# PEER expert phase: last gate batch kept on chip, unit loads moved to the sync queue, gate quads re-paced, product ring shortened and relocated

A Trainium2 kernel in raw Bass, reviewed for correctness before it was run.

## The reference

~~~python
import jax, jax.numpy as jnp
from jax import lax
import numpy as np
D_MODEL = 1024
BATCH = 1
SEQ = 512
DEPTH = 2
EPS = 1e-6
MLSTM_HEADS = 4
MLSTM_HEAD_DIM = 128
MLSTM_WIDTH = MLSTM_HEADS * MLSTM_HEAD_DIM
MLSTM_CHUNK = 128
CONV_GROUPS = 4
CONV_CH = D_MODEL // 2
CONV_K = 3
IN0_WIDTH = 4 * MLSTM_WIDTH + 2 * MLSTM_HEADS + 3 * CONV_CH
MIX0_WIDTH = MLSTM_WIDTH + CONV_CH
SB_HEADS = 16
SB_HEAD_DIM = D_MODEL // SB_HEADS
SB_BLOCK = 128
PEER_HEADS = 8
PEER_NKEYS = 128
PEER_EXPERTS = PEER_NKEYS * PEER_NKEYS
PEER_QDIM = 256
PEER_HALF = PEER_QDIM // 2
PEER_TOPK = 16
PEER_TOKEN_BLOCK = 128
kernel_name = "hybrid_mlstm_conv_stickbreak_peer"
def rmsnorm(x, g):
    xf = x.astype(jnp.float32)
    y = xf * lax.rsqrt(jnp.mean(xf * xf, axis=-1, keepdims=True) + EPS)
    return (y * g.astype(jnp.float32)).astype(x.dtype)
def ada_params(c, w, b):
    mod = jnp.einsum("bd,de->be", jax.nn.silu(c), w) + b
    return jnp.split(mod, 6, axis=-1)
def modulate(x, g, shift, scale):
    return rmsnorm(x, g) * (1 + scale[:, None, :]) + shift[:, None, :]
def mlstm_chunkwise(q, k, v, i_pre, f_pre):
    B, H, S, dh = q.shape
    L = MLSTM_CHUNK
    NC = S // L
    f32 = jnp.float32
    qc = (q.astype(f32) * dh ** -0.5).reshape(B, H, NC, L, dh)
    kc = k.astype(f32).reshape(B, H, NC, L, dh)
    vc = v.astype(f32).reshape(B, H, NC, L, dh)
    log_f = jax.nn.log_sigmoid(f_pre.astype(f32)).reshape(B, H, NC, L)
    log_i = i_pre.astype(f32).reshape(B, H, NC, L)
    b = jnp.cumsum(log_f, axis=-1)
    g_chunk = b[..., -1]
    a = g_chunk[..., None] - b + log_i
    def step(carry, inp):
        s_, n_, m_ = carry
        k_, v_, a_, g_ = inp
        m_new = jnp.maximum(g_ + m_, jnp.max(a_, axis=-1))
        decay = jnp.exp(g_ + m_ - m_new)
        w = jnp.exp(a_ - m_new[..., None])
        s_new = decay[..., None, None] * s_ + jnp.einsum("bhl,bhld,bhle->bhde", w, k_, v_)
        n_new = decay[..., None] * n_ + jnp.einsum("bhl,bhld->bhd", w, k_)
        return (s_new, n_new, m_new), (s_, n_, m_)
    init = (jnp.zeros((B, H, dh, dh), f32), jnp.zeros((B, H, dh), f32), jnp.zeros((B, H), f32))
    xs = (jnp.moveaxis(kc, 2, 0), jnp.moveaxis(vc, 2, 0), jnp.moveaxis(a, 2, 0), jnp.moveaxis(g_chunk, 2, 0))
    _, (s_prev, n_prev, m_prev) = lax.scan(step, init, xs)
    s_prev = jnp.moveaxis(s_prev, 0, 2)
    n_prev = jnp.moveaxis(n_prev, 0, 2)
    m_prev = jnp.moveaxis(m_prev, 0, 2)
    causal = jnp.tril(jnp.ones((L, L), dtype=bool))
    log_d = jnp.where(causal, b[..., :, None] - b[..., None, :] + log_i[..., None, :], -jnp.inf)
    inter_log = b + m_prev[..., None]
    m_t = jnp.maximum(inter_log, jnp.max(log_d, axis=-1))
    qk = jnp.einsum("bhcld,bhcsd->bhcls", qc, kc) * jnp.exp(log_d - m_t[..., None])
    inter_w = jnp.exp(inter_log - m_t)
    num = jnp.einsum("bhcls,bhcsd->bhcld", qk, vc) + inter_w[..., None] * jnp.einsum("bhcld,bhcde->bhcle", qc, s_prev)
    den = jnp.sum(qk, axis=-1) + inter_w * jnp.einsum("bhcld,bhcd->bhcl", qc, n_prev)
    h = num / jnp.maximum(jnp.abs(den), jnp.exp(-m_t))[..., None]
    return h.reshape(B, H, S, dh).astype(q.dtype)
def mlstm_conv_mixer(h, w_in, b_igate, b_fgate, conv_w, mlstm_norm, w_out):
    B, S, _ = h.shape
    W, Hn, dh = MLSTM_WIDTH, MLSTM_HEADS, MLSTM_HEAD_DIM
    proj = jnp.einsum("bsd,de->bse", h, w_in)
    cuts = [W, 2 * W, 3 * W, 4 * W, 4 * W + Hn, 4 * W + 2 * Hn,
            4 * W + 2 * Hn + CONV_CH, 4 * W + 2 * Hn + 2 * CONV_CH]
    q, k, v, o, gi, gf, cb, cc, ch = jnp.split(proj, cuts, axis=-1)
    def heads(t):
        return t.reshape(B, S, Hn, dh).transpose(0, 2, 1, 3)
    hm = mlstm_chunkwise(heads(q), heads(k), heads(v),
                         (gi + b_igate).transpose(0, 2, 1), (gf + b_fgate).transpose(0, 2, 1))
    hm = rmsnorm(hm.transpose(0, 2, 1, 3), mlstm_norm.reshape(Hn, dh))
    hm = hm.reshape(B, S, W) * jax.nn.sigmoid(o)
    u = cc * ch
    conv = lax.conv_general_dilated(u, conv_w[:, None, :], window_strides=(1,),
                                    padding=[(CONV_K - 1, 0)],
                                    dimension_numbers=("NWC", "WIO", "NWC"),
                                    feature_group_count=CONV_CH)
    hc = cb * conv
    return jnp.einsum("bse,ed->bsd", jnp.concatenate([hm, hc], axis=-1), w_out)
def stick_breaking_mixer(h, w_qkv, q_norm, k_norm, w_out):
    B, S, _ = h.shape
    f32 = jnp.float32
    qkv = jnp.einsum("bsd,de->bse", h, w_qkv).reshape(B, S, 3, SB_HEADS, SB_HEAD_DIM)
    q = rmsnorm(qkv[:, :, 0], q_norm).astype(f32).transpose(0, 2, 1, 3)
    k = rmsnorm(qkv[:, :, 1], k_norm).astype(f32).transpose(0, 2, 1, 3)
    v = qkv[:, :, 2].astype(f32).transpose(0, 2, 1, 3)
    scale = SB_HEAD_DIM ** -0.5
    outs = []
    for blk in range(S // SB_BLOCK):
        q0 = blk * SB_BLOCK
        kend = q0 + SB_BLOCK
        z = jnp.einsum("bhtd,bhsd->bhts", q[:, :, q0:kend], k[:, :, :kend]) * scale
        strict = jnp.arange(kend)[None, :] < (q0 + jnp.arange(SB_BLOCK))[:, None]
        log_1mb = jnp.where(strict, jax.nn.log_sigmoid(-z), 0.0)
        between = lax.cumsum(log_1mb, axis=3, reverse=True) - log_1mb
        att = jnp.where(strict, jnp.exp(jax.nn.log_sigmoid(z) + between), 0.0)
        outs.append(jnp.einsum("bhts,bhsd->bhtd", att, v[:, :, :kend]))
    o = jnp.concatenate(outs, axis=2).transpose(0, 2, 1, 3).reshape(B, S, D_MODEL).astype(h.dtype)
    return jnp.einsum("bse,ed->bsd", o, w_out)
def peer_ffn(h, w_query, sub_keys1, sub_keys2, expert_u, expert_v):
    B, S, D = h.shape
    K = PEER_TOPK
    q = jnp.einsum("bsd,de->bse", h, w_query).reshape(B, S, PEER_HEADS, 2, PEER_HALF)
    s1 = jnp.einsum("bshd,nd->bshn", q[..., 0, :], sub_keys1)
    s2 = jnp.einsum("bshd,nd->bshn", q[..., 1, :], sub_keys2)
    v1, i1 = lax.top_k(s1, K)
    v2, i2 = lax.top_k(s2, K)
    cand = (v1[..., :, None] + v2[..., None, :]).reshape(B, S, PEER_HEADS, K * K)
    top_v, top_i = lax.top_k(cand, K)
    e1 = jnp.take_along_axis(i1, top_i // K, axis=-1)
    e2 = jnp.take_along_axis(i2, top_i % K, axis=-1)
    expert = e1 * PEER_NKEYS + e2
    gate = jax.nn.softmax(top_v.astype(jnp.float32), axis=-1).astype(h.dtype)
    nb = (B * S) // PEER_TOKEN_BLOCK
    xb = h.reshape(nb, PEER_TOKEN_BLOCK, D)
    eb = expert.reshape(nb, PEER_TOKEN_BLOCK, PEER_HEADS, K)
    gb = gate.reshape(nb, PEER_TOKEN_BLOCK, PEER_HEADS, K)
    def block(args):
        xt, et, gt = args
        act = jax.nn.gelu(jnp.einsum("td,thkd->thk", xt, expert_u[et]), approximate=False) * gt
        return jnp.einsum("thk,thkd->td", act, expert_v[et])
    return lax.map(block, (xb, eb, gb)).reshape(B, S, D)
def setup_inputs(seed: int = 0) -> dict:
    key = jax.random.key(seed)
    ks = iter(jax.random.split(key, 40))
    nrm = lambda shape, s: jax.random.normal(next(ks), shape, jnp.float32) * s
    gain = lambda n: 1.0 + 0.02 * jax.random.normal(next(ks), (n,), jnp.float32)
    D = D_MODEL
    inp = {}
    inp["x"] = nrm((BATCH, SEQ, D), 1.0)
    inp["c"] = nrm((BATCH, D), 1.0)
    inp["l0_ada_w"] = nrm((D, 6 * D), 0.2 * D ** -0.5)
    inp["l0_ada_b"] = nrm((6 * D,), 0.01)
    inp["l0_norm_mix"] = gain(D)
    inp["l0_w_in"] = nrm((D, IN0_WIDTH), D ** -0.5)
    inp["l0_b_igate"] = nrm((MLSTM_HEADS,), 0.5)
    inp["l0_b_fgate"] = jnp.linspace(3.0, 6.0, MLSTM_HEADS, dtype=jnp.float32) + nrm((MLSTM_HEADS,), 0.1)
    inp["l0_conv_w"] = nrm((CONV_K, CONV_CH), CONV_K ** -0.5)
    inp["l0_mlstm_norm"] = gain(MLSTM_WIDTH)
    inp["l0_w_out"] = nrm((MIX0_WIDTH, D), MIX0_WIDTH ** -0.5)
    inp["l0_norm_ffn"] = gain(D)
    inp["l0_peer_wq"] = nrm((D, PEER_HEADS * PEER_QDIM), D ** -0.5)
    inp["l0_peer_k1"] = nrm((PEER_NKEYS, PEER_HALF), PEER_HALF ** -0.5)
    inp["l0_peer_k2"] = nrm((PEER_NKEYS, PEER_HALF), PEER_HALF ** -0.5)
    inp["l0_peer_u"] = nrm((PEER_EXPERTS, D), D ** -0.5)
    inp["l0_peer_v"] = nrm((PEER_EXPERTS, D), PEER_HEADS ** -0.5)
    inp["l1_ada_w"] = nrm((D, 6 * D), 0.2 * D ** -0.5)
    inp["l1_ada_b"] = nrm((6 * D,), 0.01)
    inp["l1_norm_mix"] = gain(D)
    inp["l1_w_qkv"] = nrm((D, 3 * D), D ** -0.5)
    inp["l1_q_norm"] = gain(SB_HEAD_DIM)
    inp["l1_k_norm"] = gain(SB_HEAD_DIM)
    inp["l1_w_out"] = nrm((D, D), D ** -0.5)
    inp["l1_norm_ffn"] = gain(D)
    inp["l1_peer_wq"] = nrm((D, PEER_HEADS * PEER_QDIM), D ** -0.5)
    inp["l1_peer_k1"] = nrm((PEER_NKEYS, PEER_HALF), PEER_HALF ** -0.5)
    inp["l1_peer_k2"] = nrm((PEER_NKEYS, PEER_HALF), PEER_HALF ** -0.5)
    inp["l1_peer_u"] = nrm((PEER_EXPERTS, D), D ** -0.5)
    inp["l1_peer_v"] = nrm((PEER_EXPERTS, D), PEER_HEADS ** -0.5)
    return inp
def reference(x, c,
              l0_ada_w, l0_ada_b, l0_norm_mix, l0_w_in, l0_b_igate, l0_b_fgate, l0_conv_w,
              l0_mlstm_norm, l0_w_out, l0_norm_ffn, l0_peer_wq, l0_peer_k1, l0_peer_k2,
              l0_peer_u, l0_peer_v,
              l1_ada_w, l1_ada_b, l1_norm_mix, l1_w_qkv, l1_q_norm, l1_k_norm, l1_w_out,
              l1_norm_ffn, l1_peer_wq, l1_peer_k1, l1_peer_k2, l1_peer_u, l1_peer_v):
    layers = [
        dict(ada_w=l0_ada_w, ada_b=l0_ada_b, norm_mix=l0_norm_mix, norm_ffn=l0_norm_ffn,
             peer=(l0_peer_wq, l0_peer_k1, l0_peer_k2, l0_peer_u, l0_peer_v),
             mix=(l0_w_in, l0_b_igate, l0_b_fgate, l0_conv_w, l0_mlstm_norm, l0_w_out)),
        dict(ada_w=l1_ada_w, ada_b=l1_ada_b, norm_mix=l1_norm_mix, norm_ffn=l1_norm_ffn,
             peer=(l1_peer_wq, l1_peer_k1, l1_peer_k2, l1_peer_u, l1_peer_v),
             mix=(l1_w_qkv, l1_q_norm, l1_k_norm, l1_w_out)),
    ]
    for layer in range(DEPTH):
        p = layers[layer]
        sh1, sc1, g1, sh2, sc2, g2 = ada_params(c, p["ada_w"], p["ada_b"])
        h = modulate(x, p["norm_mix"], sh1, sc1)
        if layer % 2 == 0:
            y = mlstm_conv_mixer(h, *p["mix"])
        else:
            y = stick_breaking_mixer(h, *p["mix"])
        x = x + (1 + g1)[:, None, :] * y
        h = modulate(x, p["norm_ffn"], sh2, sc2)
        x = x + (1 + g2)[:, None, :] * peer_ffn(h, *p["peer"])
    return x
_drawn_inputs = setup_inputs
def setup_inputs(seed=0):
    import zlib
    import numpy as np
    out = dict(_drawn_inputs(seed))
    spreads = {}
    factors = {'l0_b_igate': 43.312,
     'l0_mlstm_norm': 2.868,
     'l1_ada_b': 2.75,
     'l1_norm_mix': 3.281,
     'l1_q_norm': 6.577,
     'l1_k_norm': 6.454,
     'l1_norm_ffn': 10.156}
    for name, (base, spread) in spreads.items():
        noise = np.random.default_rng([zlib.crc32(name.encode()), seed]).standard_normal(out[name].shape)
        drawn = base * np.exp(spread * noise) if base else spread * noise
        out[name] = __import__('jax').numpy.asarray(drawn.astype(out[name].dtype))
    for name, factor in factors.items():
        out[name] = (out[name] * factor).astype(out[name].dtype)
    return out
~~~

## The kernel before

This version passed the check below.

Parts that the change does not touch are left out, as marked.

~~~python
from contextlib import ExitStack
import concourse.bass as bass
from concourse import mybir
F32 = mybir.dt.float32
F32R = mybir.dt.float32r
BF16 = mybir.dt.bfloat16
U32 = mybir.dt.uint32
ALU = mybir.AluOpType
ACT = mybir.ActivationFunctionType
AX_X = mybir.AxisListType.X
ds = bass.ds
P = 128
SEQ = 512
D = 1024
DC = D // P
EPS = 1e-6
CH = SEQ // P
HEADS = 4
SB_HEADS = 16
HD = D // SB_HEADS
PH = 8
TOPK = 16
NKEYS = 128
V_AHEAD = 3
KEPT = 4
A_RING = 8
UNIT = 4
U_EARLY = 26
QUAD = 4
FETCHED = P
DENSE_T = SEQ - FETCHED
DENSE_C = DENSE_T // P
PICKS = PH * TOPK
U_ROWS, V_ROWS = 4, 4
QUADS = DENSE_T // QUAD
QUAD_FROM = U_EARLY * DC + 12
LOW_AHEAD = 2
BATCH = 48
PIECES = 4
NBATCH = DENSE_T // BATCH
BATCH_QUADS = BATCH // QUAD
def quad_step(q):
    return QUAD_FROM + 15 * q // 2
U_GATED = quad_step(QUADS - 1) // DC + 1
FIRST_UNIT_AT = U_GATED + 4
ROWS_FROM = U_EARLY + 1
Z_HALF = 96
def rows_of(n):
    if n < ROWS_FROM:
        return range(0)
    return range(min(PICKS, 5 * (n - ROWS_FROM) // 4), min(PICKS, 5 * (n - ROWS_FROM + 1) // 4))
U_DOTS = max(rows_of(n).stop for n in range(U_EARLY, NKEYS))
Z_AT = PICKS - U_DOTS + 2
LOWEST = -3.0e38
PAIRS = ((0, 1, 16), (1, 3, 8), (3, 7, 4), (7, 15, 2), (15, 16, 1))
N_PAIRS = sum((end - first) * w for first, end, w in PAIRS)
PAIR_FROM = [sum((min(a, end) - min(a, first)) * w for first, end, w in PAIRS) for a in range(TOPK)]
MASKED = -1.0e30
HEADS_FROM = 13
ADA_FROM = 6
NO_SIGN = 0x7FFFFFFF
N_IN = 29
N_OUT = DC
N_WQ = 2 * PH
N_DENSE = 2 * NKEYS
N_QKV = 3 * DC
IN0 = 0
OUT0 = IN0 + N_IN
WQ0 = OUT0 + N_OUT
DENSE0 = WQ0 + N_WQ
QKV1 = DENSE0 + N_DENSE
OUT1 = QKV1 + N_QKV
WQ1 = OUT1 + N_OUT
DENSE1 = WQ1 + N_WQ
N_TILES = DENSE1 + N_DENSE
WQ = (WQ0, WQ1)
DENSE = (DENSE0, DENSE1)
OUTP = (OUT0, OUT1)
RING = 4
LEAD = 3
ADA = 6 * DC
def evacuators():
    dense = "a" * NKEYS + "n" * (NKEYS - DC) + "d" * DC
    layer = "d" * N_OUT + "a" * N_WQ + dense
    return "a" * N_IN + layer + "a" * N_QKV + layer
COUNTS = {"scores": N_WQ, "sc": N_WQ, "ranked": N_WQ, "gate_arg": 1, "gate_exp": 1, "ex": 3, "ex_tp": 3,
          "exT": 5, "hot": QUADS, "one": QUADS, "one_lo": QUADS, "gate_lo": 1, "g_mm": QUADS, "g_hi": QUADS, "g_out": QUADS, "stored0": 16 * PIECES * ((NBATCH + 1) // 2), "stored1": 16 * PIECES * (NBATCH // 2), "picked": 2,
          "h_rows": 1, "h_copied": 1, "v_row": 16 * PICKS // V_ROWS, "dotted": PICKS, "z_gel": 2,
          "added": PICKS, "acc": DENSE_C - 1, "y_rows": 2 * DENSE_C, "turned": DC,
          "gel_stored": 16 * (NKEYS // 4 - 1), "unit0": 16 * NKEYS // UNIT - 16, "unit1": 16 * NKEYS // UNIT, "product": NKEYS, "a_hi": NKEYS,
          "acted": NKEYS}
NORMS = ("n0", "f0", "n1", "f1")
NORM_COUNTS = {"sq": DC, "acc": DC, "sum": 1, "var": 1, "std": 1, "diag": 2, "rstd": 1, "y": DC, "hi": DC, "lo": DC}
SHIFT = {"n0": (0, 0), "f0": (0, 3 * DC), "n1": (1, 0), "f1": (1, 3 * DC)}
def counted(layer):
    return {name: n * layer for name, n in COUNTS.items()}
def normed(tag, name):
    return NORMS.index(tag) * NORM_COUNTS[name]
OUT_DOTS, V_DOTS, QKV_DOTS = 6, 18, 12
V_COL = OUT_DOTS
QKV_COL = V_COL + V_DOTS
OUT1_COL = QKV_COL + QKV_DOTS
N_ADA = 10 * DC
ADA_SPARE = 4
EVAC = evacuators()
assert len(EVAC) == N_TILES
def emptied(kind, t):
    return EVAC[:t + 1].count(kind)
def build(nc, stream, x_t, c, ada, ada_b, gains, gate_b, conv_w, mnorm, keys, qk_norm, u0, v0, u1, v1, out_t):
    ctx = ExitStack()
# ... lines 111 to 113 left out
    def sb(name, shape, dt=F32):
# ... lines 115 to 119 left out
        assert place[0] <= limit, (name, place[0], limit)
        return t
    ident = sb("ident", [P, P])
    identb = sb("identb", [P, P], BF16)
# ... lines 124 to 147 left out
    ada_w = sb("ada_w", [P, 2, D])
    raw = sb("raw", [P, RING, D])
    w_hi = sb("w_hi", [P, RING, D], F32R)
    w_lo = sb("w_lo", [P, RING, D], F32R)
# ... lines 152 to 155 left out
    h_lo = sb("h_lo", [P, DC, SEQ], F32R)
    arena = place[0]
    KB = 1024
    ada_first = sb("ada_first", [P, DC, 2, D])
    place[0] = arena + 64 * KB
    sq = sb("sq", [P, 2, SEQ])
    acc = sb("acc", [P, SEQ])
# ... lines 163 to 194 left out
    assert place[0] <= temp_at + 3 * HEADS * SEQ * 4
    place[0] = arena
    aq = sb("aq", [P, DC, SEQ])
    ak = sb("ak", [P, DC, SEQ])
# ... lines 199 to 209 left out
    negones_r = sb("negones_r", [P, P], F32R)
    place[0] = arena
    ada_out = sb("ada_out", [P, ADA_SPARE, D])
    place[0] = arena + 64 * KB
    ada_mid = sb("ada_mid", [P, ADA_SPARE, D])
    place[0] = arena
    sc = sb("sc", [P, N_WQ, CH, NKEYS])
    place[0] = arena
    pick = sb("pick", [P, TOPK, CH * PH, TOPK])
    place[0] = arena + N_WQ * SEQ * 4
    qs = sb("qs", [P, 2, SEQ])
    sc2 = sb("sc2", [P, CH, NKEYS])
# ... lines 222 to 230 left out
    ranked_end = place[0]
    place[0] = arena + N_WQ * SEQ * 4
    pos = sb("pos", [P, 2, CH * PH * TOPK], U32)
    fifteen = sb("fifteen", [P, CH * PH * TOPK], U32)
    i16d = sb("i16d", [P, CH * PH, 2, TOPK])
    place[0] = ranked_end
    assert place[0] <= limit - 4 * SEQ * 4
    place[0] = arena
    stage = sb("stage", [P, 2, NKEYS, BATCH])
    exT = sb("exT", [P, 2, DENSE_T])
    expert = sb("expert", [P, PICKS])
    gate_lo = sb("gate_lo", [P, DENSE_T])
    hot = sb("hot", [P, 2, 2, QUAD, NKEYS], F32R)
    gate_hi = hot[:, 0, 0].rearrange("p t e -> p (t e)")[:, 0:DENSE_T]
    place[0] = max(place[0], ranked_end)
    h_rows = sb("h_rows", [P, D])
    row_of = sb("row_of", [P, PICKS], U32)
    share = sb("share", [P, PICKS])
    z = sb("z", [P, PICKS])
    u_rows = sb("u_rows", [P, U_ROWS, D])
    assert place[0] <= limit - 4 * DENSE_T * 4 - (limit % 64)
    place[0] = arena
    y_rows = sb("y_rows", [P, DENSE_C, D])
    place[0] = hot_at
    plane = sb("plane", [P, 2, QUAD, 2, NKEYS], F32R)
    gel_at = limit - 4 * DENSE_T * 4 - (limit % 64)
    place[0] = gel_at
    gel = sb("gel", [P, 4, DENSE_T])
    place[0] = arena
    gates = sb("gates", [P, 2, NBATCH, UNIT, BATCH])
    gin = sb("gin", [P, 2, UNIT, DENSE_T])
    a_hi = sb("a_hi", [P, A_RING, DENSE_T], F32R)
    a_lo = sb("a_lo", [P, A_RING, DENSE_T], F32R)
    assert place[0] <= ranked_end
    place[0] = h_lo_at
    v_rows = sb("v_rows", [P, V_ROWS, D])
    place[0] = h_hi_at
    fetched = sb("fetched", [P, D])
    g_dram = [nc.dram_tensor(f"g_dram{l}", (NBATCH, P, NKEYS, BATCH), F32, kind="Internal").ap()
              for l in range(2)]
    gel_dram = [nc.dram_tensor(f"gel_dram{l}", (NKEYS, P, DENSE_T), F32, kind="Internal").ap() for l in range(2)]
    banks = ctx.enter_context(nc.psum_tensor("banks", [P, RING, SEQ], F32))
    bank = [banks[:, i, :] for i in range(RING)]
    gbank = [ctx.enter_context(nc.psum_tensor(f"gbank{i}", [P, QUAD, 2, NKEYS], F32)) for i in range(2)]
    misc = [gbank[i // 2][:, 2 * (i % 2):2 * (i % 2) + 2].rearrange("p t n e -> p (t n e)") for i in range(4)]
    keys_at = bank[2][:, 0:NKEYS]
    high_part = bank[2][:, NKEYS:]
    posf = gbank[1][:].rearrange("p (n t) m e -> p n (t m e)", n=2)
    sums = [[misc[2], misc[3]], [bank[2], bank[3]], [bank[0], bank[1]]]
    sems = {}
    def S(name):
        if name not in sems:
            sems[name] = ctx.enter_context(nc.semaphore(name))
        return sems[name]
    landed = [S(f"landed{i}") for i in range(RING)]
    split_hi, split_lo, tile_done = S("split_hi"), S("split_lo"), S("tile_done")
    emptied_sem = {"a": S("emptied_a"), "d": S("emptied_d")}
    def wait(eng, sem, value):
        if isinstance(value, int) and value <= 0:
            return
        eng.wait_ge(sem, value)
    def zq(h, j, n):
        b = (bank, misc)[h % 2][min(j, 2)]
        return b[:, 0:P] if j == 3 else b[:, n * P:]
    def obank(h):
        return (bank, misc)[h % 2][3]
    together = (1, 2, 4, 4)
    block = ctx.enter_context(nc.Block())
    @block.sync
    def _(sp_):
        def load(i, s):
            sp_.dma_start(raw[:, s, :], stream[ds(i * RING + s, 1), :, :].rearrange("a p n -> p (a n)")
                          ).then_inc(landed[s], 16)
        for k in range(DC):
            if k < RING:
                load(0, k)
            sp_.dma_start(ada_first[:, k, :, :], ada[0:2 * DC].rearrange("(s k) p n -> k p s n", s=2)[k]
                          ).then_inc(S(f"ada_first{k}"), 16)
        full = N_TILES // RING
        with sp_.Fori(1, full) as i:
            for s in range(RING):
                sp_.wait_ge(split_lo, i * RING + s - RING + 1)
                load(i, s)
        for t in range(full * RING, N_TILES):
            sp_.wait_ge(split_lo, t - RING + 1)
            load(full, t - full * RING)
        sp_.wait_ge(S("out_stored"), 16 * DC)
    @block.gpsimd
    def _(pool):
        def link(ins, n=[0]):
            n[0] += 1
            ins.then_inc(S("pool_link"), 1)
            pool.wait_ge(S("pool_link"), n[0])
        for dst, src in ((adab, ada_b), (gain, gains), (gateb, gate_b), (convw, conv_w), (mnormc, mnorm),
                         (keysT, keys), (qkn, qk_norm)):
            pool.dma_start(dst[:], src).then_inc(S("small_landed"), 16)
        for t, v in ((ident, 0.0), (identb, 0.0), (ones, 1.0), (mean, 1.0 / D), (halfones, 1.0), (negtri, -1.0),
                     (masked, MASKED), (causal, 1.0), (rowsel, 0.0)):
            last = pool.memset(t[:], v)
        link(last)
        for t in (ident, identb):
            pool.affine_select(out=t[:], in_=t[:], compare_op=ALU.not_equal, fill=1.0, base=0,
                               pattern=[[-1, P]], channel_multiplier=1)
        pool.affine_select(out=rowsel[:], in_=rowsel[:], compare_op=ALU.not_equal, fill=1.0, base=0,
                           pattern=[[-1, HEADS], [0, P]], channel_multiplier=1)
        for t in (negtri, masked):
            pool.affine_select(out=t[:], in_=t[:], compare_op=ALU.is_ge, fill=0.0, base=0,
# ... lines 338 to 346 left out
        def low(t, off=0):
            s = t % RING
            pool.wait_ge(split_hi, t + 1 + off)
            pool.tensor_tensor(w_lo[:, s, :], raw[:, s, :], w_hi[:, s, :].bitcast(F32),
                               ALU.subtract).then_inc(split_lo, 1)
        def lows(first, end):
            wait(pool, split_lo, first)
            rounds = (end - first) // RING
            with pool.Fori(0, rounds) as i:
                for t in range(first, first + RING):
                    low(t, i * RING)
            for t in range(first + rounds * RING, end):
                low(t)
        def u_fetch(layer, j):
            past = counted(layer)
            wait(pool, S("dotted"), past["dotted"] + j - U_ROWS + 1)
            pool.indirect_dma_start(u_rows[:, j % U_ROWS, :], None, (u0, u1)[layer],
                                    bass.IndirectOffsetOnAxis(ap=row_of[:, j:j + 1], axis=0)
                                    ).then_inc(S(f"u_row{layer}_{j % U_ROWS}"), 16)
        def v_fetch(layer, j):
            past = counted(layer)
            wait(pool, S("added"), past["added"] + j - V_ROWS + 1)
            pool.indirect_dma_start(v_rows[:, j % V_ROWS, :], None, (v0, v1)[layer],
                                    bass.IndirectOffsetOnAxis(ap=row_of[:, j:j + 1], axis=0)
                                    ).then_inc(S(f"v_row{j % V_ROWS}"), 16)
        def peer(layer):
            past = counted(layer)
            for n in range(U_EARLY, U_GATED):
                if n == U_EARLY:
                    pool.wait_ge(S("picked"), past["picked"] + 2)
                    for j in range(U_ROWS - 1):
                        u_fetch(layer, j)
                low(DENSE[layer] + n + LOW_AHEAD)
                for j in rows_of(n):
                    u_fetch(layer, j + U_ROWS - 1)
            for j in range(rows_of(U_GATED).start + U_ROWS - 1, min(PICKS, U_DOTS + U_ROWS - 1)):
                u_fetch(layer, j)
            pool.wait_ge(tile_done, DENSE[layer] + NKEYS)
            for j in range(PICKS):
                v_fetch(layer, j)
# ... lines 387 to 393 left out
    def _(act):
        def high(t, off=0):
            if t >= N_TILES:
                return
            s = t % RING
            act.wait_ge(landed[s], 16 * (t // RING + 1) + off * (16 // RING))
            wait(act, tile_done, t - RING + 1 + off)
            act.activation(w_hi[:, s, :], raw[:, s, :], ACT.Copy).then_inc(split_hi, 1)
        def link(ins, n=[0]):
            n[0] += 1
# ... lines 404 to 416 left out
        def v_ada_load(i):
            n = 4 * DC + i
            act.wait_ge(S("ada_used"), 4 * DC + V_COL + max(i - 1, 0))
            act.dma_start(ada_w[:, n % 2, :], ada[6 * DC + V_COL + i]).then_inc(S(f"ada{n % 2}"), 16)
        def spare_load(tile, col, first, i):
            if i >= ADA_SPARE:
                act.wait_ge(S("ada_used"), 4 * DC + col + i - ADA_SPARE + 1)
# ... lines 424 to 526 left out
        def peer(layer):
# ... lines 528 to 542 left out
            scores_out(N_WQ - 1)
            t0 = DENSE[layer]
            stored = [S(f"gel_stored{s}") for s in range(4)]
            def u_tile(n, off=0, quads=()):
                t, s = t0 + n, n % 4
                high(t + LEAD, off)
                for q in quads:
                    gates_high(q)
                    if q + 2 < QUADS:
                        low_planes(q + 2)
                act.wait_ge(tile_done, t + 1 + off)
                wait(act, stored[s], past["gel_stored"] + 16 * (n // 4) + off * 4)
                act.activation(gel[:, s, :], bank[t % 2][:, 0:DENSE_T], ACT.Gelu).then_inc(emptied_sem["a"], 1)
                if n >= NKEYS - KEPT:
                    return
                act.wait_ge(emptied_sem["a"], emptied("a", t) + off)
                act.dma_start(gel_dram[layer][ds(n + off, 1)].rearrange("a p t -> p (a t)"), gel[:, s, :]
                              ).then_inc(stored[s], 16)
            for n in range(4):
                u_tile(n)
# ... lines 563 to 565 left out
            last.then_inc(S("h_copied"), 1)
            first = 16
            with act.Fori(0, (first - 4) // 4) as i:
                for n in range(4, 8):
                    u_tile(n, i * 4)
            for n in range(first, first + 4):
                u_tile(n)
            act.wait_ge(S("gate_arg"), past["gate_arg"] + 1)
            act.activation(ex[:, 2, :, :], ex[:, 2, :, :], ACT.Exp).then_inc(S("gate_exp"), 1)
            for n in range(first + 4, U_EARLY):
                u_tile(n)
            act.wait_ge(S("ex_tp"), past["ex_tp"] + 3)
            for n in range(2):
                act.activation(exT[:, n, :], misc[n][:, 0:DENSE_T], ACT.Copy).then_inc(S("exT"), 1)
            act.activation(gate_hi, misc[2][:, 0:DENSE_T], ACT.Copy).then_inc(S("exT"), 1)
            act.activation(keys_at, iota[:], ACT.Copy).then_inc(S("exT"), 1)
            act.wait_ge(S("exT"), past["exT"] + 3)
            act.activation(high_part, gate_hi.bitcast(F32), ACT.Copy).then_inc(S("exT"), 1)
            def low_planes(q):
                if q == 0:
                    act.wait_ge(S("gate_lo"), past["gate_lo"] + 1)
                act.wait_ge(S("hot"), past["hot"] + q + 1)
                for u in range(QUAD):
                    last = act.activation(plane[:, q % 2, u, 1, :], hot[:, q % 2, 1, u, :].bitcast(F32), ACT.Copy,
                                          scale=gate_lo[:, QUAD * q + u:QUAD * q + u + 1])
                last.then_inc(S("one_lo"), 1)
            def gates_high(q):
                b, o = q // BATCH_QUADS, QUAD * (q % BATCH_QUADS)
                act.wait_ge(S("g_mm"), past["g_mm"] + q + 1)
                if b >= 2 and o == 0:
                    act.wait_ge(S(f"stored{b % 2}"), past[f"stored{b % 2}"] + 16 * PIECES * (b // 2))
                act.activation(stage[:, b % 2, :, o:o + QUAD], gbank[q % 2][:, :, 0].rearrange("p t e -> p e t"),
                               ACT.Copy).then_inc(S("g_hi"), 1)
            def store_piece(b, i):
                own = slice(i * NKEYS // PIECES, (i + 1) * NKEYS // PIECES)
                act.wait_ge(S("g_out"), past["g_out"] + BATCH_QUADS * (b + 1))
                act.dma_start(g_dram[layer][b][:, own].rearrange("p e t -> p (e t)"),
                              stage[:, b % 2, own, :].rearrange("p e t -> p (e t)")).then_inc(S(f"stored{b % 2}"), 16)
            def load_unit(u, off=0):
                if not isinstance(off, int) or u >= 2:
                    act.wait_ge(S("acted"), past["acted"] + UNIT * (u - 1) + off * UNIT)
                b = u % 2
                own = ds((u * UNIT - KEPT) % NKEYS, UNIT)
                act.dma_start(gates[:, b, :, :, :], g_dram[layer].rearrange("b p e t -> p b e t")[
                    :, :, own, :]).then_inc(S(f"unit{b}"), 16)
                if u * UNIT >= KEPT:
                    act.dma_start(gin[:, b, :, :], gel_dram[layer].rearrange("e p t -> p e t")[
                        :, own, :]).then_inc(S(f"unit{b}"), 16)
            def a_high(n, off=0):
                x = gel[:, n % 4, :] if n < KEPT else gin[:, n // UNIT % 2, n % UNIT, :]
                act.wait_ge(S("product"), past["product"] + n + 1 + off)
                act.activation(a_hi[:, n % A_RING, :], x, ACT.Copy).then_inc(S("a_hi"), 1)
            low_planes(0)
            low_planes(1)
            batch_at = {quad_step(BATCH_QUADS * b + BATCH_QUADS - 1) // DC + 1: b for b in range(NBATCH)}
            for n in range(U_EARLY, NKEYS):
                u_tile(n, quads=[q for q in range(QUADS) if quad_step(q) // DC == n])
                for i in range(PIECES):
                    if n - i in batch_at and (i == 0 or batch_at[n - i] < NBATCH - 1):
                        store_piece(batch_at[n - i], i)
                if batch_at.get(n) == NBATCH - 1:
                    for i in range(1, PIECES):
                        store_piece(NBATCH - 1, i)
                if n == FIRST_UNIT_AT:
                    for s in range(2):
                        act.wait_ge(S(f"stored{s}"), past[f"stored{s}"] + 16 * PIECES * ((NBATCH + 1 - s) // 2))
                    for s in range(4):
                        act.wait_ge(stored[s], past["gel_stored"] + 16 * (2 * UNIT // 4))
                    for u in range(2):
                        load_unit(u)
                m = n - NKEYS + V_AHEAD
                if m >= 0:
                    a_high(m)
            for s in range(4):
                act.wait_ge(stored[s], past["gel_stored"] + 16 * (NKEYS // 4 - 1))
            def gelu_rows(n):
                own = slice(n * Z_HALF, Z_HALF if n == 0 else PICKS)
                act.wait_ge(S("dotted"), past["dotted"] + own.stop)
                act.activation(z[:, own], z[:, own], ACT.Gelu).then_inc(S("z_gel"), 1)
            for v in range(NKEYS):
                if v == 0:
                    gelu_rows(0)
                if v == Z_AT:
                    gelu_rows(1)
                high(t0 + NKEYS + v + LEAD)
                n = v + V_AHEAD
                if n % UNIT == 0 and n // UNIT + 1 < NKEYS // UNIT:
                    load_unit(n // UNIT + 1)
                if n < NKEYS:
                    a_high(n)
                if layer == 0 and v % 7 == 0 and v // 7 < V_DOTS:
                    v_ada_load(v // 7)
            def summed(c):
                if c < DENSE_C - 1:
                    act.wait_ge(S("acc"), past["acc"] + c + 1)
                else:
                    act.wait_ge(tile_done, t0 + 2 * NKEYS)
            for c in range(DENSE_C):
                summed(c)
                act.activation(y_rows[:, c, 0:SEQ], sums[c][0][:], ACT.Copy).then_inc(S("y_rows"), 1)
            if layer == 0:
                for k in range(DC):
                    square("n1", k, (emptied_sem["d"], emptied("d", t0 + 2 * NKEYS - DC + k)))
        projected_out(0)
        peer(0)
        norm("n1")
        def root(m):
            act.wait_ge(S("qk_var"), m + 1)
            act.activation(qrs[:], qrs[:], ACT.Sqrt).then_inc(S("qk_std"), 1)
# ... lines 675 to 742 left out
        for m in range(DC):
            act.wait_ge(emptied_sem["d"], emptied("d", N_TILES - 1) - DC + m + 1)
            act.dma_start(out_t[:, m, :], xT[:, m, :]).then_inc(S("out_stored"), 16)
    @block.tensor
    def _(pe):
        def tile(t, hi, lo, off=0, ready=None, width=SEQ, more=None):
            b = bank[t % RING]
            pe.wait_ge(split_lo, t + 1 + off)
            if t >= RING:
                k = EVAC[t - RING]
# ... lines 753 to 767 left out
        def u_tile(t, off=0, ready=None):
            pe.wait_ge(split_lo, t + 1 + off)
            pe.wait_ge(emptied_sem["a"], emptied("a", t - 2) + off)
            out = bank[t % 2][:, 0:DENSE_T]
# ... lines 772 to 780 left out
        def v_tile(layer, v):
            t = DENSE[layer] + NKEYS + v
            past = counted(layer)
            pe.wait_ge(split_lo, t + 1)
            pe.wait_ge(S("acted"), past["acted"] + v + 1)
            if v == 0:
                pe.wait_ge(emptied_sem["a"], emptied("a", t - 1))
                pe.wait_ge(S("g_out"), past["g_out"] + QUADS)
            hi, lo = w_hi[:, t % RING, :], w_lo[:, t % RING, :]
            for c in range(DENSE_C):
# ... lines 791 to 799 left out
        def turn_sums(layer):
# ... lines 801 to 803 left out
            for k in range(DC):
                if k >= 4:
                    pe.wait_ge(emptied_sem["d"], emptied("d", DENSE[layer] + 2 * NKEYS - DC + k - 4))
                own = slice(k * P, (k + 1) * P)
                for c in range(CH):
# ... lines 809 to 821 left out
        def begin(t):
            pe.wait_ge(split_lo, t + 1)
            if t >= RING:
                pe.wait_ge(emptied_sem[EVAC[t - RING]], emptied(EVAC[t - RING], t - RING))
        def highs(t, k, first):
            w = slice(k * P, (k + 1) * P)
            pe.matmul(bank[t % RING][:], w_hi[:, t % RING, w], h_hi[:, k, :], start=first, stop=False)
# ... lines 829 to 867 left out
        def head_work(h, step):
# ... lines 869 to 892 left out
            elif step == 2:
# ... lines 894 to 896 left out
                for b, vn, st, done in ((misc[1], lambda k: ones[:], P, "den"),
                                        (misc[2], lambda k: v_nat[:, k, 0:P], 0, "num")):
                    for k in range(CH):
                        c_ = slice(k * P, (k + 1) * P)
                        last = pe.matmul(b[:, c_], vn(k), pt[:, c_], start=True, stop=(k == 0))
                        if k:
                            last = pe.matmul(b[:, c_], state[:, k - 1, st:st + P], qw[:, h, c_],
                                             start=False, stop=True)
                    last.then_inc(S(done), 1)
                pe.matmul(misc[0][:], rowsel[:, h, :], emrow[:], start=True, stop=True
                          ).then_inc(S("em_mm"), 1)
# ... lines 908 to 951 left out
        def peer(layer):
# ... lines 953 to 991 left out
            def gate_quad(q):
                pe.wait_ge(S("one"), past["one"] + q + 1)
                pe.wait_ge(S("one_lo"), past["one_lo"] + q + 1)
                if q >= 2:
                    pe.wait_ge(S("g_out"), past["g_out"] + q - 1)
                for u in range(QUAD):
                    last = pe.matmul(gbank[q % 2][:, u].rearrange("p n e -> p (n e)"), hot[:, q % 2, 0, u, :],
                                     plane[:, q % 2, u].rearrange("p n e -> p (n e)"), start=True, stop=True)
                last.then_inc(S("g_mm"), 1)
            quad_at = {quad_step(q): q for q in range(QUADS)}
            def gate_quads(n):
# ... lines 1003 to 1084 left out
    def _(dve):
# ... lines 1086 to 1098 left out
        def spare_dot(tile, col, r):
            b = r % ADA_SPARE
            dve.wait_ge(S(f"ada_spare{b}"), 16 * (r // ADA_SPARE + 1))
            dve.tensor_tensor_reduce(tile[:, b, :], tile[:, b, :], cvec[:], 1.0, 0.0, ALU.mult, ALU.add,
                                     mod[:, 1, col:col + 1]).then_inc(S("ada_used"), 1)
        def biased(first, end):
            return dve.tensor_tensor(mod[:, 1, first:end], mod[:, 1, first:end], adab[:, 1, first:end], ALU.add)
        def columns(n, l, part):
# ... lines 1107 to 1179 left out
        H = P // 2
# ... lines 1181 to 1221 left out
        dve.wait_ge(S("cols"), 3)
        def by_chunk(ap):
            return ap.rearrange("p (c n) -> p c n", c=CH)
        def head_work(h, step):
# ... lines 1226 to 1328 left out
        def peer(layer):
# ... lines 1330 to 1402 left out
            dve.scalar_tensor_tensor(out=expert[:], in0=last_ex[0], scalar=float(NKEYS), in1=last_ex[1],
                                     op0=ALU.mult, op1=ALU.add).then_inc(S("picked"), 1)
            dve.wait_ge(S("picked"), past["picked"] + 1)
            dve.tensor_copy(row_of[:], expert[:])
            dve.tensor_copy(share[:], last_ex[2]).then_inc(S("picked"), 1)
            dve.wait_ge(S("exT"), past["exT"] + 5)
            dve.tensor_tensor(gate_lo[:], misc[2][:, 0:DENSE_T], gate_hi.bitcast(F32), ALU.subtract
                              ).then_inc(S("gate_lo"), 1)
            dve.wait_ge(S("gate_lo"), past["gate_lo"] + 1)
            def low(t, off=0):
                s = t % RING
                dve.wait_ge(split_hi, t + 1 + off)
                dve.tensor_tensor(w_lo[:, s, :], raw[:, s, :], w_hi[:, s, :].bitcast(F32),
                                  ALU.subtract).then_inc(split_lo, 1)
            def one_hots(q):
                tok = slice(QUAD * q, QUAD * q + QUAD)
                full = [P, 2, QUAD, NKEYS]
                if q >= 2:
                    dve.wait_ge(S("g_mm"), past["g_mm"] + q - 1)
                dve.tensor_tensor(hot[:, q % 2], keys_at.unsqueeze(1).unsqueeze(1).to_broadcast(full),
                                  exT[:, 0:2, tok].unsqueeze(3).to_broadcast(full),
                                  ALU.is_equal).then_inc(S("hot"), 1)
                dve.wait_ge(S("hot"), past["hot"] + q + 1)
                wide = [P, QUAD, NKEYS]
                dve.tensor_tensor(plane[:, q % 2, :, 0, :], hot[:, q % 2, 1].bitcast(F32),
                                  high_part[:, tok].unsqueeze(2).to_broadcast(wide), ALU.mult
                                  ).then_inc(S("one"), 1)
            def gates_out(q):
                b, o = q // BATCH_QUADS, QUAD * (q % BATCH_QUADS)
                sums = stage[:, b % 2, :, o:o + QUAD]
                dve.wait_ge(S("g_hi"), past["g_hi"] + q + 1)
                dve.tensor_tensor(sums, sums, gbank[q % 2][:, :, 1].rearrange("p t e -> p e t"), ALU.add
                                  ).then_inc(S("g_out"), 1)
            one_hots(0)
            one_hots(1)
# ... lines 1438 to 1442 left out
            def add_row(j):
                if j in (0, Z_HALF):
                    own = slice(j, PICKS if j else Z_HALF)
                    dve.wait_ge(S("z_gel"), past["z_gel"] + (2 if j else 1))
                    link(dve.tensor_tensor(share[:, own], share[:, own], z[:, own], ALU.mult))
                row = v_rows[:, j % V_ROWS, :]
                dve.wait_ge(S(f"v_row{j % V_ROWS}"), past["v_row"] + 16 * (j // V_ROWS + 1))
                if j == 0:
                    add = dve.tensor_scalar(fetched[:], row, share[:, 0:1], None, ALU.mult)
                else:
                    dve.wait_ge(S("added"), past["added"] + j)
                    add = dve.scalar_tensor_tensor(out=fetched[:], in0=row, scalar=share[:, j:j + 1], in1=fetched[:],
                                                   op0=ALU.mult, op1=ALU.add)
                add.then_inc(S("added"), 1)
            def product(n, off=0):
                u, j = n // UNIT, n % UNIT
                if j == 0:
                    dve.wait_ge(S(f"unit{u % 2}"), past[f"unit{u % 2}"] + 32 * (u // 2 + 1) - (0 if u % 2 else 16))
                x = gin[:, u % 2, j, :]
                if n < KEPT:
                    dve.wait_ge(emptied_sem["a"], emptied("a", DENSE[layer] + NKEYS - KEPT + n))
                    x = gel[:, n % 4, :]
                dve.tensor_tensor(x.rearrange("p (b t) -> p b t", b=NBATCH),
                                  x.rearrange("p (b t) -> p b t", b=NBATCH),
                                  gates[:, u % 2, :, j, :], ALU.mult).then_inc(S("product"), 1)
            def a_low(n, off=0):
                hi, lo = a_hi[:, n % A_RING, :], a_lo[:, n % A_RING, :]
                dve.wait_ge(S("a_hi"), past["a_hi"] + n + 1 + off)
                x = gel[:, n % 4, :] if n < KEPT else gin[:, n // UNIT % 2, n % UNIT, :]
                dve.tensor_tensor(lo, x, hi.bitcast(F32), ALU.subtract
                                  ).then_inc(S("acted"), 1)
            q = 0
            for n in range(U_EARLY, NKEYS):
                if n == U_GATED:
                    dve.wait_ge(split_lo, DENSE[layer] + U_GATED + LOW_AHEAD)
                if n >= U_GATED:
                    low(DENSE[layer] + n + LOW_AHEAD)
                while q < QUADS and quad_step(q) < (n + 1) * DC:
                    if q + 2 < QUADS:
                        one_hots(q + 2)
                    gates_out(q)
                    q += 1
                for j in rows_of(n):
                    dot(j)
                if n >= NKEYS - V_AHEAD:
                    product(n - NKEYS + V_AHEAD)
                    a_low(n - NKEYS + V_AHEAD)
            for v in range(NKEYS):
                if v + LOW_AHEAD < NKEYS:
                    low(DENSE[layer] + NKEYS + v + LOW_AHEAD)
                if v + V_AHEAD < NKEYS:
                    product(v + V_AHEAD)
                if U_DOTS + v < PICKS:
                    dot(U_DOTS + v)
                add_row(v)
                if v + V_AHEAD < NKEYS:
                    a_low(v + V_AHEAD)
                if layer == 0 and v % 7 == 2 and v // 7 < V_DOTS:
                    v_mod_dot(v // 7)
            def summed(c):
                if c < DENSE_C - 1:
                    dve.wait_ge(S("acc"), past["acc"] + c + 1)
                else:
                    dve.wait_ge(tile_done, DENSE[layer] + 2 * NKEYS)
            for c in range(DENSE_C):
                summed(c)
                dve.tensor_copy(y_rows[:, c, SEQ:], sums[c][1][:]).then_inc(S("y_rows"), 1)
            for k in range(DC):
                t = DENSE[layer] + 2 * NKEYS - DC + k
                dve.wait_ge(S("turned"), past["turned"] + k + 1)
                dve.wait_ge(emptied_sem["d"], emptied("d", t) - DC)
                dve.scalar_tensor_tensor(out=xT[:, k, :], in0=misc[k % 4][:],
                                         scalar=g1p[:, 2 * layer + 1, k:k + 1], in1=xT[:, k, :], op0=ALU.mult,
                                         op1=ALU.add).then_inc(emptied_sem["d"], 1)
                if layer == 0 and k:
                    add_square("n1", k - 1)
        output(0)
# ... lines 1520 to 1525 left out
        for m in range(2 * DC):
# ... lines 1527 to 1530 left out
            link(dve.reciprocal(qrs[:], qrs[:]))
            which, k = divmod(m, DC)
            dve.scalar_tensor_tensor(out=(aq, ak)[which][:, k, :], in0=qf[:, m % 2, :],
                                     scalar=qkn[:, which:which + 1], in1=qrs[:], op0=ALU.mult, op1=ALU.mult
# ... lines 1535 to 1576 left out
def kernel(**inputs):
# ... lines 1578 to 1590 left out
    W = HEADS * P
# ... lines 1592 to 1615 left out
    args = [nc.dram_tensor(k + "_dram", v.shape, F32, kind="ExternalInput").ap() for k, v in data.items()]
    out_t = nc.dram_tensor("out_dram", (P, DC, SEQ), F32, kind="ExternalOutput").ap()
# ... lines 1618 to 1621 left out
~~~

## The change

The eighth gate batch no longer goes through DRAM. It stays in the second half of `stage`, and `product` multiplies its 48 tokens straight from there, while the first seven batches are still stored and reloaded in units. The gate quads can therefore spread over almost all of the U tiles. The unit loads move from the scalar engine to the sync queue, interleaved with the weight stream. `a_hi` and `a_lo` shrink to four slots and move above `stage`.

~~~diff
--- before.py
+++ after.py
@@ -22,9 +22,9 @@
 TOPK = 16
 NKEYS = 128
 V_AHEAD = 3
 KEPT = 4
-A_RING = 8
+A_RING = 4
 UNIT = 4
 U_EARLY = 26
 QUAD = 4
 FETCHED = P
@@ -37,13 +37,16 @@
 LOW_AHEAD = 2
 BATCH = 48
 PIECES = 4
 NBATCH = DENSE_T // BATCH
+STORED = NBATCH - 1
+REST = STORED * BATCH
 BATCH_QUADS = BATCH // QUAD
 def quad_step(q):
-    return QUAD_FROM + 15 * q // 2
+    return QUAD_FROM + 49 * q // 6
 U_GATED = quad_step(QUADS - 1) // DC + 1
-FIRST_UNIT_AT = U_GATED + 4
+FIRST_UNIT_AT = NKEYS - 8
+UNIT_LEAD = 6
 ROWS_FROM = U_EARLY + 1
 Z_HALF = 96
 def rows_of(n):
     if n < ROWS_FROM:
@@ -83,9 +86,9 @@
     dense = "a" * NKEYS + "n" * (NKEYS - DC) + "d" * DC
     layer = "d" * N_OUT + "a" * N_WQ + dense
     return "a" * N_IN + layer + "a" * N_QKV + layer
 COUNTS = {"scores": N_WQ, "sc": N_WQ, "ranked": N_WQ, "gate_arg": 1, "gate_exp": 1, "ex": 3, "ex_tp": 3,
-          "exT": 5, "hot": QUADS, "one": QUADS, "one_lo": QUADS, "gate_lo": 1, "g_mm": QUADS, "g_hi": QUADS, "g_out": QUADS, "stored0": 16 * PIECES * ((NBATCH + 1) // 2), "stored1": 16 * PIECES * (NBATCH // 2), "picked": 2,
+          "exT": 5, "hot": QUADS, "one": QUADS, "one_lo": QUADS, "gate_lo": 1, "g_mm": QUADS, "g_hi": QUADS, "g_out": QUADS, "stored0": 16 * PIECES * ((STORED + 1) // 2), "stored1": 16 * PIECES * (STORED // 2), "picked": 2,
           "h_rows": 1, "h_copied": 1, "v_row": 16 * PICKS // V_ROWS, "dotted": PICKS, "z_gel": 2,
           "added": PICKS, "acc": DENSE_C - 1, "y_rows": 2 * DENSE_C, "turned": DC,
           "gel_stored": 16 * (NKEYS // 4 - 1), "unit0": 16 * NKEYS // UNIT - 16, "unit1": 16 * NKEYS // UNIT, "product": NKEYS, "a_hi": NKEYS,
           "acted": NKEYS}
@@ -256,18 +259,19 @@
     gel_at = limit - 4 * DENSE_T * 4 - (limit % 64)
     place[0] = gel_at
     gel = sb("gel", [P, 4, DENSE_T])
     place[0] = arena
-    gates = sb("gates", [P, 2, NBATCH, UNIT, BATCH])
+    gates = sb("gates", [P, 2, STORED, UNIT, BATCH])
     gin = sb("gin", [P, 2, UNIT, DENSE_T])
+    place[0] = arena + 2 * NKEYS * BATCH * 4
     a_hi = sb("a_hi", [P, A_RING, DENSE_T], F32R)
     a_lo = sb("a_lo", [P, A_RING, DENSE_T], F32R)
     assert place[0] <= ranked_end
     place[0] = h_lo_at
     v_rows = sb("v_rows", [P, V_ROWS, D])
     place[0] = h_hi_at
     fetched = sb("fetched", [P, D])
-    g_dram = [nc.dram_tensor(f"g_dram{l}", (NBATCH, P, NKEYS, BATCH), F32, kind="Internal").ap()
+    g_dram = [nc.dram_tensor(f"g_dram{l}", (STORED, P, NKEYS, BATCH), F32, kind="Internal").ap()
               for l in range(2)]
     gel_dram = [nc.dram_tensor(f"gel_dram{l}", (NKEYS, P, DENSE_T), F32, kind="Internal").ap() for l in range(2)]
     banks = ctx.enter_context(nc.psum_tensor("banks", [P, RING, SEQ], F32))
     bank = [banks[:, i, :] for i in range(RING)]
@@ -305,16 +309,48 @@
             if k < RING:
                 load(0, k)
             sp_.dma_start(ada_first[:, k, :, :], ada[0:2 * DC].rearrange("(s k) p n -> k p s n", s=2)[k]
                           ).then_inc(S(f"ada_first{k}"), 16)
-        full = N_TILES // RING
-        with sp_.Fori(1, full) as i:
-            for s in range(RING):
-                sp_.wait_ge(split_lo, i * RING + s - RING + 1)
-                load(i, s)
-        for t in range(full * RING, N_TILES):
-            sp_.wait_ge(split_lo, t - RING + 1)
-            load(full, t - full * RING)
+        def load_after(t, off=0):
+            sp_.wait_ge(split_lo, t - RING + 1 + off)
+            sp_.dma_start(raw[:, t % RING, :], stream[ds(t + off, 1), :, :].rearrange("a p n -> p (a n)")
+                          ).then_inc(landed[t % RING], 16)
+        def loads(first, end):
+            rounds = (end - first) // RING
+            with sp_.Fori(0, rounds) as i:
+                for t in range(first, first + RING):
+                    load_after(t, i * RING)
+            for t in range(first + rounds * RING, end):
+                load_after(t)
+        def load_unit(layer, u):
+            past = counted(layer)
+            if u >= 2:
+                sp_.wait_ge(S("acted"), past["acted"] + UNIT * (u - 1))
+            own = ds((u * UNIT - KEPT) % NKEYS, UNIT)
+            sp_.dma_start(gates[:, u % 2, :, :, :], g_dram[layer].rearrange("b p e t -> p b e t")[
+                :, :, own, :]).then_inc(S(f"unit{u % 2}"), 16)
+            if u * UNIT >= KEPT:
+                if u == 2:
+                    for s in range(4):
+                        sp_.wait_ge(S(f"gel_stored{s}"), past["gel_stored"] + 16 * (NKEYS // 4 - 1))
+                sp_.dma_start(gin[:, u % 2, :, :], gel_dram[layer].rearrange("e p t -> p e t")[
+                    :, own, :]).then_inc(S(f"unit{u % 2}"), 16)
+        done = RING
+        for layer in range(2):
+            past, v0_ = counted(layer), DENSE[layer] + NKEYS
+            loads(done, DENSE[layer] + FIRST_UNIT_AT + UNIT_LEAD)
+            for s in range(2):
+                sp_.wait_ge(S(f"stored{s}"), past[f"stored{s}"] + 16 * PIECES * ((STORED + 1 - s) // 2))
+            for s in range(4):
+                sp_.wait_ge(S(f"gel_stored{s}"), past["gel_stored"] + 16 * (2 * UNIT // 4))
+            for u in range(2):
+                load_unit(layer, u)
+            for t in range(DENSE[layer] + FIRST_UNIT_AT + UNIT_LEAD, v0_ + NKEYS):
+                u, r = divmod(t - v0_ + 1, UNIT)
+                if r == 0 and u >= 2:
+                    load_unit(layer, u)
+                load_after(t)
+            done = v0_ + NKEYS
         sp_.wait_ge(S("out_stored"), 16 * DC)
     @block.gpsimd
     def _(pool):
         def link(ins, n=[0]):
@@ -600,40 +636,20 @@
                 own = slice(i * NKEYS // PIECES, (i + 1) * NKEYS // PIECES)
                 act.wait_ge(S("g_out"), past["g_out"] + BATCH_QUADS * (b + 1))
                 act.dma_start(g_dram[layer][b][:, own].rearrange("p e t -> p (e t)"),
                               stage[:, b % 2, own, :].rearrange("p e t -> p (e t)")).then_inc(S(f"stored{b % 2}"), 16)
-            def load_unit(u, off=0):
-                if not isinstance(off, int) or u >= 2:
-                    act.wait_ge(S("acted"), past["acted"] + UNIT * (u - 1) + off * UNIT)
-                b = u % 2
-                own = ds((u * UNIT - KEPT) % NKEYS, UNIT)
-                act.dma_start(gates[:, b, :, :, :], g_dram[layer].rearrange("b p e t -> p b e t")[
-                    :, :, own, :]).then_inc(S(f"unit{b}"), 16)
-                if u * UNIT >= KEPT:
-                    act.dma_start(gin[:, b, :, :], gel_dram[layer].rearrange("e p t -> p e t")[
-                        :, own, :]).then_inc(S(f"unit{b}"), 16)
             def a_high(n, off=0):
                 x = gel[:, n % 4, :] if n < KEPT else gin[:, n // UNIT % 2, n % UNIT, :]
                 act.wait_ge(S("product"), past["product"] + n + 1 + off)
                 act.activation(a_hi[:, n % A_RING, :], x, ACT.Copy).then_inc(S("a_hi"), 1)
             low_planes(0)
             low_planes(1)
-            batch_at = {quad_step(BATCH_QUADS * b + BATCH_QUADS - 1) // DC + 1: b for b in range(NBATCH)}
+            batch_at = {quad_step(BATCH_QUADS * b + BATCH_QUADS - 1) // DC + 1: b for b in range(STORED)}
             for n in range(U_EARLY, NKEYS):
                 u_tile(n, quads=[q for q in range(QUADS) if quad_step(q) // DC == n])
                 for i in range(PIECES):
-                    if n - i in batch_at and (i == 0 or batch_at[n - i] < NBATCH - 1):
+                    if n - i in batch_at:
                         store_piece(batch_at[n - i], i)
-                if batch_at.get(n) == NBATCH - 1:
-                    for i in range(1, PIECES):
-                        store_piece(NBATCH - 1, i)
-                if n == FIRST_UNIT_AT:
-                    for s in range(2):
-                        act.wait_ge(S(f"stored{s}"), past[f"stored{s}"] + 16 * PIECES * ((NBATCH + 1 - s) // 2))
-                    for s in range(4):
-                        act.wait_ge(stored[s], past["gel_stored"] + 16 * (2 * UNIT // 4))
-                    for u in range(2):
-                        load_unit(u)
                 m = n - NKEYS + V_AHEAD
                 if m >= 0:
                     a_high(m)
             for s in range(4):
@@ -648,10 +664,8 @@
                 if v == Z_AT:
                     gelu_rows(1)
                 high(t0 + NKEYS + v + LEAD)
                 n = v + V_AHEAD
-                if n % UNIT == 0 and n // UNIT + 1 < NKEYS // UNIT:
-                    load_unit(n // UNIT + 1)
                 if n < NKEYS:
                     a_high(n)
                 if layer == 0 and v % 7 == 0 and v // 7 < V_DOTS:
                     v_ada_load(v // 7)
@@ -1461,11 +1475,14 @@
                 x = gin[:, u % 2, j, :]
                 if n < KEPT:
                     dve.wait_ge(emptied_sem["a"], emptied("a", DENSE[layer] + NKEYS - KEPT + n))
                     x = gel[:, n % 4, :]
-                dve.tensor_tensor(x.rearrange("p (b t) -> p b t", b=NBATCH),
-                                  x.rearrange("p (b t) -> p b t", b=NBATCH),
-                                  gates[:, u % 2, :, j, :], ALU.mult).then_inc(S("product"), 1)
+                if n == 0:
+                    dve.wait_ge(S("g_out"), past["g_out"] + QUADS)
+                loaded = x[:, 0:REST].rearrange("p (b t) -> p b t", b=STORED)
+                dve.tensor_tensor(loaded, loaded, gates[:, u % 2, :, j, :], ALU.mult)
+                dve.tensor_tensor(x[:, REST:], x[:, REST:], stage[:, STORED % 2, (n - KEPT) % NKEYS, :],
+                                  ALU.mult).then_inc(S("product"), 1)
             def a_low(n, off=0):
                 hi, lo = a_hi[:, n % A_RING, :], a_lo[:, n % A_RING, :]
                 dve.wait_ge(S("a_hi"), past["a_hi"] + n + 1 + off)
                 x = gel[:, n % 4, :] if n < KEPT else gin[:, n // UNIT % 2, n % UNIT, :]
~~~

## The check

The check is the build for the chip, then a run in the instruction-level simulator with its race detector on. The run must end, and the outputs must be finite and agree with the reference within bounds. The ways it can end:

A. it passes
B. a data race: two accesses to the same memory (SBUF, PSUM or DRAM) that nothing orders, a PSUM bank conflict among them
C. a semaphore race: a wait that different increments can meet, or an increment or clear that is not ordered with a wait and can change what the wait sees
D. deadlock or hang: instructions wait on each other for ever, whether the build finds the cycle, the simulator stops, or the run times out
E. NaN or inf turns up in an output or on the way
F. wrong values: finite, but they differ from the reference by more than the check allows
G. a read of memory that was never written or still holds another tile's data, or an access out of bounds
H. the build refuses the kernel: no space, an operand or instruction that the hardware rules do not allow, or a check of the builder such as low-precision accumulation
I. the chip stops the program with an error

## The review, before the run

**Constants.** `STORED` is 7 and `REST` is 336. `quad_step(95)` is 220+775=995, inside tile 124, so `U_GATED` is 125. Pool lowers tiles through `DENSE+126` and DVE starts at `DENSE+127`, so none is skipped. The u-row fetches end at 127.

**Arena layout.** `stage` slot 0 is bytes 0–24576 and slot 1 is 24576–49152. `gates` is 10752 bytes and `gin` 12288, ending at 23040, so both stay inside slot 0. Batch 7 uses slot 1 (`STORED % 2`). The new `a_hi`/`a_lo` occupy 49152–61440, over `exT`, `expert`, `gate_lo` and part of `hot`. `product(0)` waits `g_out >= past + QUADS`, which implies that every gate matmul, one-hot and low plane is finished. `a_high` and `a_low` come after that product. The remaining build risk is the `ranked_end` assert, whose value is hidden.

**A_RING = 4.** At trip v, `a_high(v+3)` reuses the slot of v-1. Just before it, `high(t0 + NKEYS + v + LEAD)` waits `tile_done >= t0+NKEYS+v`, so `v_tile(v-1)` is done. `a_low` follows through `a_hi`. Safe.

**Stores.** Batches 0, 2, 4, 6 give `stored0` 256; batches 1, 3, 5 give `stored1` 192. Both match `COUNTS` and the sync waits. Batch 6's pieces are issued at n=113–116, before the sync engine can block anything by waiting for them. Batch 7 waits `stored1` 192 before reusing slot 1. No deadlock.

**Product.** The two DVE instructions touch disjoint columns 0–335 and 336–383. Only the second increments, as `row_of`/`share` already do. Expert index `(n - KEPT) % NKEYS` agrees with `own`.

**Unit loads: least trusted.** The old code guarded with `n // UNIT + 1 < NKEYS // UNIT`. The new loop runs `for t in range(..., v0_ + NKEYS)` with `u, r = divmod(t - v0_ + 1, UNIT)` and only `if r == 0 and u >= 2`.
- Unit 2 goes at `v0_+7` and unit 31 at `v0_+123`.
- At the last trip, t = `v0_+127`, `divmod(128, 4)` is (32, 0), so `load_unit(layer, 32)` is issued. Only units 0–31 exist.

Unit 32 waits `acted >= past + 124`, which is met, so it does not hang. Its index is `ds(124, 4)`, so it is not out of bounds. Three things follow.

1. It copies `gel_dram` rows 124–127 into `gin` slot 0. `u_tile` returns before storing for `n >= NKEYS - KEPT`, so those rows were never written and hold NaN. No product reads them, so the NaN should not reach the output, but a simulator check on DMA sources could stop here.

2. No layer-0 consumer waits for these two transfers. Their targets are arena bytes 0–5376 and 10752–16896. `y_rows` occupies 0–12288, and Act writes `y_rows[:, 0, 0:SEQ]` after waiting only on `acc`. DVE's writes overlap too, also without a wait on `unit0`. The Trainium skill's "DMA: Bandwidth & Descriptors" says completion is not FIFO per issuing engine. This may be an unordered write against write.

3. `unit0` ends layer 0 at 496+32=528, while `counted(1)` says 496. Layer 1's `product(0)` waits for 512, already passed, so this wait no longer shows that unit 0 has landed. Unit 2 waits for 544, which is 528 plus unit 0's 16. The `unit0` wait of every even unit in layer 1 is met too early in the same way.

Values may survive, because loads run about five trips ahead. The race detector should still object. The first suspect pair is the layer-0 unit-32 DMA against `y_rows`; the never-written read comes slightly earlier if the simulator checks DMA sources.

A 5, B 43, C 9, D 2, E 15, F 2, G 21, H 2, I 1.

Forecast: B

## The result

The version produced NaN or inf.

~~~text
NonfiniteError: gel_dram0 has 196608 nan elements, 100%
~~~

## The repair

A later version passed the same check. Against the failing version:

~~~diff
--- before.py
+++ after.py
@@ -340,19 +340,19 @@
             loads(done, DENSE[layer] + FIRST_UNIT_AT + UNIT_LEAD)
             for s in range(2):
                 sp_.wait_ge(S(f"stored{s}"), past[f"stored{s}"] + 16 * PIECES * ((STORED + 1 - s) // 2))
             for s in range(4):
                 sp_.wait_ge(S(f"gel_stored{s}"), past["gel_stored"] + 16 * (2 * UNIT // 4))
             for u in range(2):
                 load_unit(layer, u)
             for t in range(DENSE[layer] + FIRST_UNIT_AT + UNIT_LEAD, v0_ + NKEYS):
                 u, r = divmod(t - v0_ + 1, UNIT)
-                if r == 0 and u >= 2:
+                if r == 0 and 2 <= u < NKEYS // UNIT:
                     load_unit(layer, u)
                 load_after(t)
             done = v0_ + NKEYS
         sp_.wait_ge(S("out_stored"), 16 * DC)
     @block.gpsimd
     def _(pool):
         def link(ins, n=[0]):
             n[0] += 1
             ins.then_inc(S("pool_link"), 1)
~~~

## Why

**The fault.** The new sync loop has a lower bound on the unit number but no upper one:

`for t in range(DENSE[layer] + FIRST_UNIT_AT + UNIT_LEAD, v0_ + NKEYS):`
`u, r = divmod(t - v0_ + 1, UNIT)`
`if r == 0 and u >= 2:`

There are `NKEYS // UNIT` = 32 units, numbered 0 to 31. Unit u is issued at t = `v0_` + 4u − 1, so unit 31 goes at `v0_ + 123`. The last trip is t = `v0_ + 127`, where `divmod(128, 4)` is (32, 0). Both tests hold, and `load_unit(layer, 32)` is issued. The removed Act code had the missing bound: `n // UNIT + 1 < NKEYS // UNIT`.

**How the message comes about.**
1. Unit 32 waits `acted` >= past + 4·31 = past + 124, which the layer reaches, so it proceeds.
2. Its rows are `ds((u * UNIT - KEPT) % NKEYS, UNIT)`: (128 − 4) % 128 = 124, so rows 124 to 127. Subtracting `KEPT` makes the index of this unit past the end a legal one.
3. The `g_dram` rows 124 to 127 are valid; unit 0 reads the same ones.
4. `if u * UNIT >= KEPT:` is 128 >= 4, so the `gin` load is issued too. For unit 0 this test is false, because experts 124 to 127 stay in `gel`.
5. `u_tile` returns at `if n >= NKEYS - KEPT:` before its store, so `gel_dram` rows 124 to 127 are never written and hold the simulator's NaN.

The count fits. Four rows of 128 partitions and 384 tokens are 4·128·384 = 196608 elements. The whole of `gel_dram0` has 128 rows, or 6291456 elements, so the message describes one four-row read in layer 0 in which every element is NaN. Units 1 to 31 read rows 0 to 123, which are stored.

**The repair.** One line changes, to `if r == 0 and 2 <= u < NKEYS // UNIT:`. At the last trip u is 32, so neither transfer is issued; units 2 to 31 are unaffected. The repaired version passed the same check with nothing else altered, so the new gate pacing, the smaller product ring, the on-chip last batch and the move to the sync queue in itself did not cause the failure.

**Cure or silence.** It is a cure, because the stray unit had two further effects that disappear with it.
- Its targets, `gates` slot 0 and `gin` slot 0, overlap `y_rows`, and no layer-0 consumer waits for the two transfers.
- It added 32 to `unit0`: 496 + 32 = 528, while `counted(1)` gives 496. In layer 1, unit 0's wait for 512 would already be met. Unit 2's wait for 544 would be met after unit 0's 16.

**Not settled.** The run stopped at the NaN source, so whether the race detector would have reported the `y_rows` overlap or the layer-1 reads is not run. No output value was compared either. Whether the NaN would have reached an output is not shown either way: no `product` reads unit 32's data, but bytes 10752 to 12287 of its `gin` target lie in `y_rows`.

## On a chip

Reading the unwritten rows would itself do no harm, since by the code no `product` consumes them. The extra 32 on `unit0` would leave the even units' waits in layer 1 met too early. This rests on the code; no chip run is shown.

## The review in hindsight

The review named the cause but chose another letter. It found the missing upper bound, counted `divmod(128, 4)` as (32, 0), and saw that rows 124 to 127 of `gel_dram` are never stored.

The step that went wrong is the ranking: "No product reads them, so the NaN should not reach the output, but a simulator check on DMA sources could stop here." It gave more weight to the later overlap than to the check on DMA sources that it had itself named. It then forecast B, though it had written that "the never-written read comes slightly earlier if the simulator checks DMA sources".

The order of events in the code favoured the earlier one. The `gin` transfer must read its source before it can be the writer that overlaps `y_rows`, and all of that source is unwritten, hence NaN in the simulator. The `gates` transfer reads valid rows, and the writes to `y_rows` that it overlaps are issued by Act and DVE only after their loops over the V tiles. The check asks how the run ends, and E covers a NaN "on the way" as well as in an output. The letter given 43 belonged to a suspected consequence further down the same fault, while E got 15 and G 21.

The `unit0` arithmetic (528 against 496) and the overlap with `y_rows` agree with the code, though the run ended without reporting either.

## What to carry to other kernels

When a loop is moved to another engine and rewritten with a new index, compare its first and last trips with both bounds of the old guard. Here a dropped upper bound issued one unit too many. An offset or a modulo in an address can turn an overrun into a legal read of the wrong rows, which a bounds check will not catch; count the rows that the producer actually stores. When one fault has several consequences, order them by when they happen: a transfer whose source was never written was stopped at the source, though no `product` used the data.
